# Last expert pair's gate and up weights loaded in quarters, with part of the final expert's gate-up product moved earlier on the tensor engine

A Trainium2 kernel in raw Bass, reviewed for correctness before it was run.

## The reference

~~~python
import jax, jax.numpy as jnp
from jax import lax
import numpy as np
D_MODEL = 2048
BATCH = 1
SEQ = 256
DEPTH = 1
DEC_BATCH = 8
DEC_SEQ = 4
PAST_LEN = 2048
PAGE_SIZE = 128
D_MIX = D_MODEL
D_CONV = D_MIX // 2
D_POOL = D_MIX - D_CONV
CONV_HEADS = 8
CONV_WIDTH = 31
POOL_WINDOWS = (2, 4, 8, 16)
N_POOL_GROUPS = len(POOL_WINDOWS)
POOL_GROUP_DIM = D_POOL // N_POOL_GROUPS
POOL_MAX_W = max(POOL_WINDOWS)
N_EXPERT_GROUPS = 4
EXPERTS_PER_GROUP = 8
N_EXPERTS = N_EXPERT_GROUPS * EXPERTS_PER_GROUP
TOP_K_IN_GROUP = 2
D_EXPERT = 512
PROJ_COLS = 2 * D_CONV + D_POOL
EPS = 1e-6
kernel_name = "hymba_conv_pool_hiermoe_step"
def rmsnorm(x, g):
    xf = x.astype(jnp.float32)
    y = xf * lax.rsqrt(jnp.mean(xf * xf, axis=-1, keepdims=True) + EPS)
    return (y * g.astype(jnp.float32)).astype(x.dtype)
def layernorm(x, g, b):
    xf = x.astype(jnp.float32)
    mu = jnp.mean(xf, axis=-1, keepdims=True)
    var = jnp.mean(jnp.square(xf - mu), axis=-1, keepdims=True)
    y = (xf - mu) * lax.rsqrt(var + EPS)
    return (y * g.astype(jnp.float32) + b.astype(jnp.float32)).astype(x.dtype)
def conv_mixer(v, gate, buf, w_dw, b_dw, ln_g, ln_b):
    a = v * jax.nn.sigmoid(gate)
    ext = jnp.concatenate([buf.astype(a.dtype), a], axis=1)
    y = lax.conv_general_dilated(
        ext, w_dw[:, None, :], window_strides=(1,), padding='VALID',
        dimension_numbers=('NWC', 'WIO', 'NWC'), feature_group_count=D_CONV)
    y = layernorm(y + b_dw, ln_g, ln_b)
    return jax.nn.silu(y), ext[:, -(CONV_WIDTH - 1):]
def pool_mixer(u, buf, pos0, w_pool, pool_scale):
    B, T, _ = u.shape
    P = POOL_MAX_W - 1
    ext = jnp.concatenate([buf.astype(u.dtype), u], axis=1)
    c = jnp.cumsum(ext.astype(jnp.float32), axis=1)
    c = jnp.pad(c, ((0, 0), (1, 0), (0, 0)))
    pos = pos0 + jnp.arange(T, dtype=jnp.float32)
    means = []
    for g, w in enumerate(POOL_WINDOWS):
        sl = slice(g * POOL_GROUP_DIM, (g + 1) * POOL_GROUP_DIM)
        s = c[:, P + 1:P + 1 + T, sl] - c[:, P + 1 - w:P + 1 - w + T, sl]
        cnt = jnp.minimum(pos + 1.0, float(w))
        means.append(s / cnt[None, :, None])
    mean = jnp.concatenate(means, axis=-1)
    s = (mean - u.astype(jnp.float32)).astype(u.dtype)
    s = s.reshape(B, T, N_POOL_GROUPS, POOL_GROUP_DIM)
    out = jnp.einsum('btgc,gcd->btgd', s, w_pool).reshape(B, T, D_POOL) * pool_scale
    return out, ext[:, -P:]
def hier_moe(h, w_rg, b_rg, w_re, b_re, w_gate, w_up, w_down):
    B, T, D = h.shape
    hf = h.reshape(-1, D)
    N = hf.shape[0]
    glog = (hf @ w_rg).astype(jnp.float32) + b_rg.astype(jnp.float32)
    gprob = jax.nn.softmax(glog, axis=-1)
    g_sel = jnp.argmax(glog, axis=-1)
    p_g = jnp.take_along_axis(gprob, g_sel[:, None], axis=-1)
    elog = ((hf @ w_re).astype(jnp.float32) + b_re.astype(jnp.float32)).reshape(N, N_EXPERT_GROUPS, EXPERTS_PER_GROUP)
    elog_sel = jnp.take_along_axis(elog, g_sel[:, None, None], axis=1)[:, 0]
    top_v, top_i = lax.top_k(elog_sel, TOP_K_IN_GROUP)
    w_top = jax.nn.softmax(top_v, axis=-1) * p_g
    expert_id = g_sel[:, None] * EXPERTS_PER_GROUP + top_i
    gates = jnp.sum(jax.nn.one_hot(expert_id, N_EXPERTS, dtype=jnp.float32) * w_top[..., None], axis=1)
    y = jnp.zeros((N, D), jnp.float32)
    for e in range(N_EXPERTS):
        a = jax.nn.silu(hf @ w_gate[e]) * (hf @ w_up[e])
        y = y + gates[:, e:e + 1] * (a @ w_down[e]).astype(jnp.float32)
    return y.astype(h.dtype).reshape(B, T, D)
def layer(x, pos0, conv_buf, pool_buf, g_mix, w_in, w_dw, b_dw, ln_g, ln_b, w_pool, pool_scale, w_out,
          g_ffn, w_rg, b_rg, w_re, b_re, w_gate, w_up, w_down):
    h = rmsnorm(x, g_mix)
    p = h @ w_in
    v, gate, u = p[..., :D_CONV], p[..., D_CONV:2 * D_CONV], p[..., 2 * D_CONV:]
    yc, new_conv = conv_mixer(v, gate, conv_buf, w_dw, b_dw, ln_g, ln_b)
    yp, new_pool = pool_mixer(u, pool_buf, pos0, w_pool, pool_scale)
    x = x + jnp.concatenate([yc, yp], axis=-1) @ w_out
    x = x + hier_moe(rmsnorm(x, g_ffn), w_rg, b_rg, w_re, b_re, w_gate, w_up, w_down)
    return x, new_conv, new_pool
def setup_inputs(seed: int = 0) -> dict:
    key = jax.random.key(seed)
    ks = jax.random.split(key, 24)
    f = jnp.float32
    nrm = lambda k, shape, s: jax.random.normal(k, shape, f) * s
    return {
        "x_prompt": nrm(ks[0], (BATCH, SEQ, D_MODEL), 1.0),
        "x_sample": nrm(ks[1], (DEC_BATCH, DEC_SEQ, D_MODEL), 1.0),
        "state_conv": nrm(ks[2], (DEPTH, DEC_BATCH, CONV_WIDTH - 1, D_CONV), 0.5),
        "state_pool": nrm(ks[3], (DEPTH, DEC_BATCH, POOL_MAX_W - 1, D_POOL), 1.0),
        "g_mix": 1.0 + nrm(ks[4], (DEPTH, D_MODEL), 0.02),
        "w_in": nrm(ks[5], (DEPTH, D_MODEL, PROJ_COLS), D_MODEL ** -0.5),
        "w_dw": nrm(ks[6], (DEPTH, CONV_WIDTH, D_CONV), CONV_WIDTH ** -0.5),
        "b_dw": nrm(ks[7], (DEPTH, D_CONV), 0.02),
        "ln_g": 1.0 + nrm(ks[8], (DEPTH, D_CONV), 0.02),
        "ln_b": nrm(ks[9], (DEPTH, D_CONV), 0.02),
        "w_pool": nrm(ks[10], (DEPTH, N_POOL_GROUPS, POOL_GROUP_DIM, POOL_GROUP_DIM), POOL_GROUP_DIM ** -0.5),
        "pool_scale": 1.0 + nrm(ks[11], (DEPTH, D_POOL), 0.1),
        "w_out": nrm(ks[12], (DEPTH, D_MIX, D_MODEL), 0.5 * D_MIX ** -0.5),
        "g_ffn": 1.0 + nrm(ks[13], (DEPTH, D_MODEL), 0.02),
        "w_rg": nrm(ks[14], (DEPTH, D_MODEL, N_EXPERT_GROUPS), D_MODEL ** -0.5),
        "b_rg": nrm(ks[15], (DEPTH, N_EXPERT_GROUPS), 0.01),
        "w_re": nrm(ks[16], (DEPTH, D_MODEL, N_EXPERTS), D_MODEL ** -0.5),
        "b_re": nrm(ks[17], (DEPTH, N_EXPERTS), 0.01),
        "w_gate": nrm(ks[18], (DEPTH, N_EXPERTS, D_MODEL, D_EXPERT), D_MODEL ** -0.5),
        "w_up": nrm(ks[19], (DEPTH, N_EXPERTS, D_MODEL, D_EXPERT), D_MODEL ** -0.5),
        "w_down": nrm(ks[20], (DEPTH, N_EXPERTS, D_EXPERT, D_MODEL), D_EXPERT ** -0.5),
        "g_final": 1.0 + nrm(ks[21], (D_MODEL,), 0.02),
    }
def reference(x_prompt, x_sample, state_conv, state_pool, g_mix, w_in, w_dw, b_dw, ln_g, ln_b, w_pool,
              pool_scale, w_out, g_ffn, w_rg, b_rg, w_re, b_re, w_gate, w_up, w_down, g_final):
    xp, xs = x_prompt, x_sample
    conv_p, conv_s, pool_p, pool_s = [], [], [], []
    for l in range(DEPTH):
        wl = (g_mix[l], w_in[l], w_dw[l], b_dw[l], ln_g[l], ln_b[l], w_pool[l], pool_scale[l], w_out[l],
              g_ffn[l], w_rg[l], b_rg[l], w_re[l], b_re[l], w_gate[l], w_up[l], w_down[l])
        zc = jnp.zeros((xp.shape[0], CONV_WIDTH - 1, D_CONV), xp.dtype)
        zp = jnp.zeros((xp.shape[0], POOL_MAX_W - 1, D_POOL), xp.dtype)
        xp, ncp, npp = layer(xp, 0, zc, zp, *wl)
        xs, ncs, nps = layer(xs, PAST_LEN, state_conv[l], state_pool[l], *wl)
        conv_p.append(ncp); conv_s.append(ncs); pool_p.append(npp); pool_s.append(nps)
    y_prompt = rmsnorm(xp, g_final)
    y_sample = rmsnorm(xs, g_final)
    return (y_prompt, y_sample, jnp.stack(conv_p), jnp.stack(conv_s), jnp.stack(pool_p), jnp.stack(pool_s))
_drawn_inputs = setup_inputs
def setup_inputs(seed=0):
    import zlib
    import numpy as np
    out = dict(_drawn_inputs(seed))
    spreads = {}
    factors = {'ln_g': 3.552, 'b_rg': 68.228, 'g_final': 21.127, 'ln_b': 10.268, 'b_re': 6.452}
    for name, (base, spread) in spreads.items():
        noise = np.random.default_rng([zlib.crc32(name.encode()), seed]).standard_normal(out[name].shape)
        drawn = base * np.exp(spread * noise) if base else spread * noise
        out[name] = __import__('jax').numpy.asarray(drawn.astype(out[name].dtype))
    for name, factor in factors.items():
        out[name] = (out[name] * factor).astype(out[name].dtype)
    return out
~~~

## The kernel before

This version passed the check below.

Parts that the change does not touch are left out, as marked.

~~~python
import concourse.bass as bass
from concourse import mybir
from contextlib import ExitStack
F32 = mybir.dt.float32
I32 = mybir.dt.int32
ALU = mybir.AluOpType
ACT = mybir.ActivationFunctionType
AXX = mybir.AxisListType.X
P = 128
D = 2048
KT = D // P
SEQ, NSEQ, SLEN = 256, 8, 4
NS = NSEQ * SLEN
NTOK = SEQ + NS
TS = (128, 128, 32)
T0 = (0, 128, 256)
TT = len(TS)
LANDING = (2, 0, 1)
assert sum(TS) == NTOK and T0[2] == SEQ and TS[2] == NS
QC = D // 4
CT = 8
DC = CT * P
W, HC = 31, 30
PERC = 2 * W + 4
HP = 15
AEXT = HC + NTOK
ULINE = HP + SEQ + NSEQ * (HP + SLEN)
SM0 = HP + SEQ
NE, NG, EG = 32, 4, 8
FE = 512
NR = NG + NE
EPS = 1e-6
BIG = 1e30
BLK = 64
CAP = 64
OVP = (2 * NTOK // CAP + 1) // 2
PAIRS = NE // 2
NBLK = 2 * (PAIRS + OVP)
PAD = 4096
AWAKE_START = (7, 4, 2)
AWAKE_SCALE = 8
HISTB = (4, 6, 7, 5, 4, 6)
AWAKE_ROUTE = (4, 2)
ROWB = (2, 3, 4, 0, 1)
SELB = (0, 1, 7, 0)
PARTB = ((0, 1, 6, 7), (4, 5, 2, 3))
GU_WORDS = KT * 2 * FE
WD_WORDS = (FE // P) * D
O_HT = 0
O_UL = O_HT + KT * NTOK
O_HIST = O_UL + CT * ULINE
O_ST = O_HIST + CT * NSEQ * HC
O_PROW = O_ST + CT * NTOK
O_AW = O_PROW + DC
O_HW = O_AW + 2 * AEXT
O_ACC = O_HW + 2 * NSEQ * (HC + SLEN)
O_VW = O_ACC + 2 * NTOK
O_SG = O_VW + 2 * NTOK
assert O_SG + 2 * NTOK <= GU_WORDS and CT * NTOK <= GU_WORDS - O_AW
O_MIX = GU_WORDS
O_WDR = O_MIX + CT * NTOK
O_WS = O_HIST
assert 4 * ULINE <= CT * NSEQ * HC
O_YC = O_MIX + KT * NTOK
O_AK = O_YC + CT * NTOK
AK = HC + NS
UK = HP + NS
O_UK = O_AK + CT * AK
assert 3 * TT * P <= 4 * NTOK and 4 * TT * NBLK <= KT * NR and D // 2 <= 4 * NTOK
assert D <= CT * NTOK and O_YC <= GU_WORDS + 3 * D
assert O_UK + CT * UK <= GU_WORDS + WD_WORDS
WSLOT = KT * 2 * P
# ... lines 73 to 87 left out
def hybrid_decoder_step(nc, x_prompt, x_sample, state_conv, state_pool, g_mix, w_in, w_dw, b_dw, ln_g, ln_b,
# ... lines 89 to 91 left out
    with ctx:
        def sb(name, shape, dt=F32):
            return ctx.enter_context(nc.sbuf_tensor(name, shape, dt))
        def sem(name):
            return ctx.enter_context(nc.semaphore(name))
        yexp_dram = nc.dram_tensor("expert_rows", [NTOK * 4, D // 2], F32).ap()
# ... lines 98 to 173 left out
        ps = [ctx.enter_context(nc.psum_tensor(f"bank{b}", [P, 512], F32)) for b in range(8)]
        def words(t, off, n, parts=P):
            return t[0:parts, off:off + n]
        def dyn(t, off, n, parts=P):
            return t[0:parts, bass.DynSlice(off, n)]
        nmean, lnv, lnr, lnt = (words(lns, a * NTOK, NTOK) for a in range(4))
        ylast = words(lns, 0, D // 2)
# ... lines 181 to 197 left out
        strow = words(arena, O_HT, 2 * DC, AK).rearrange("p (a c) -> p a c", a=2)
        wgu = words(arena, 0, GU_WORDS).rearrange("p (c g k f) -> p c g k f", c=2, g=2, k=8)
        wdn = [[words(arena, GU_WORDS + 2 * h * D, 2 * D) for h in range(2)],
               [words(xT, 0, 2 * D), words(stage, 2 * D, 2 * D)]]
        wgu_first = words(stage, D, D).rearrange("p (g k f) -> p g k f", g=2, k=2)
        wsl = [words(stage, a * WSLOT, WSLOT).rearrange("p (k c) -> p k c", k=KT) for a in range(2)]
        xgT = words(stage, 0, D).rearrange("p (k s) -> p k s", k=KT)
        xTk = xT[:, :].rearrange("p (k t) -> p k t", k=KT)
        x1p = x1r[:, :, :].rearrange("r t (k p) -> r t p k", k=KT)
# ... lines 207 to 212 left out
        lastP = words(wr, NTOK, 2 * P).rearrange("p (m c) -> p m c", m=2)
        wdr = words(arena, O_WDR, DC, W)
        diag = words(x1w, 0, TT * P).rearrange("p (t c) -> p t c", t=TT)
        ohw = words(x1w, 0, 2 * TT * P).rearrange("p (c s) -> p c s", c=2 * TT)
        hot = words(x1w, 2 * TT * P, TT * P).rearrange("p (t s) -> p t s", t=TT)
        hot0 = words(x1w, 0, TT * P).rearrange("p (t s) -> p t s", t=TT)
        ohb = words(wr, 0, 2 * TT * NBLK).rearrange("p (c s) -> p c s", c=2 * TT)
        ohg = words(wr, 2 * TT * NBLK, 2 * TT * NBLK).rearrange("p (c s) -> p c s", c=2 * TT)
        lastT = words(wr, 0, NTOK)
        last_hot = [words(x1w, c * TT * P, TT * P).rearrange("p (t s) -> p t s", t=TT) for c in range(2)]
        logT = words(x1w, 2 * NTOK, NTOK, BLK + NR)
        sq_sum = words(x1w, 0, 2 * NTOK).rearrange("p (j t) -> p j t", j=2)
        sq_pair = [words(ysb[:, s, :], 0, 2 * NTOK).rearrange("p (j t) -> p j t", j=2) for s in range(2)]
        wr3 = wr[:, :].rearrange("p (k c) -> p k c", k=KT)
        wdT3 = wdT[:, :].rearrange("p (j w) -> p j w", j=CT)
        pgm, pgf, pbd, plg, plb, pps = (pvT[:, a:b] for a, b in ((0, 16), (16, 32), (32, 40), (40, 48), (48, 56), (56, 64)))
        x_in = [sem(f"x_in{t}") for t in range(TT)]
        pv_in = sem("pv_in")
        gfp_in = sem("gfp_in")
        wdr_in = sem("wdr_in")
        st_in = sem("st_in")
        wr_in = sem("wr_in")
        bias_in = sem("bias_in")
        gfin_in = sem("gfin_in")
        half_in = sem("half_in")
        slot_in = [sem(f"slot_in{a}") for a in range(2)]
        first_in = sem("first_in")
        gu_in = [sem(f"gu_in{c}") for c in range(2)]
        wd_in = [[sem(f"wd_in{s}{h}") for h in range(2)] for s in range(2)]
        st_out = sem("st_out")
        old_out = sem("old_out")
        y_out = [sem(f"y_out{s}") for s in range(2)]
        fin_out = sem("fin_out")
        prod_ready = sem("prod_ready")
        const_ready = sem("const_ready")
        pool_chain = sem("pool_chain")
        work_ready = sem("work_ready")
        keep_ready = sem("keep_ready")
        s_ready = sem("s_ready")
        dcur_ready = sem("dcur_ready")
        ysb_free = [sem(f"ysb_free{s}") for s in range(2)]
        scattered = sem("scattered")
        waited = sem("waited")
        zero_ready = sem("zero_ready")
        zero_out = sem("zero_out")
        yg_in = [[sem(f"yg_in{t}{c}") for c in range(2)] for t in range(2)]
        yq_in = [sem(f"yq_in{c}") for c in range(2)]
        act_over = sem("act_over")
        rest_zero = sem("rest_zero")
        x1n_ready = sem("x1n_ready")
        x1q_ready = sem("x1q_ready")
        squared2 = sem("squared2")
        total_mm = sem("total_mm")
        token_ready = sem("token_ready")
        pvT_mm = sem("pvT_mm")
# ... lines 268 to 285 left out
        xgT_mm = sem("xgT_mm")
        gu_used = sem("gu_used")
        at_mm = sem("at_mm")
        wd_used = sem("wd_used")
# ... lines 290 to 349 left out
        wpool = w_pool[0].rearrange("g (a p) d -> p (g a) d", p=P)
        wgate = w_gate[0].rearrange("e (p k) f -> p e k f", p=P)
        wup = w_up[0].rearrange("e (p k) f -> p e k f", p=P)
        wdown = w_down[0].rearrange("e (h p j) d -> p e h j d", h=2, j=2)
        xs_rows = x_sample.rearrange("b t d -> (b t) d")
        COL = 2 * P
        @block.sync
        def _(sp):
# ... lines 358 to 367 left out
            for c in range(4):
                sp.wait_ge(vg_mm if c < 2 else u_mm, 14 + 2 * c if c < 2 else 2 * c - 2)
                sp.dma_start(wsl[c % 2], win[:, :, 2 * DC + (3 - c) * COL:2 * DC + (4 - c) * COL]).then_inc(slot_in[c % 2], 16)
            sp.wait_ge(u_mm, 6)
            sp.dma_start(wsl[0][:, 0:CT, :], wpool).then_inc(slot_in[0], 16)
            def load_gu(e, c, g, s=0):
                k = 2 if s == 1 and c == 0 else 8 * c
                w = (wgate, wup)[g][:, bass.DynSlice(e, 1), k:8 * c + 8, :].rearrange("p o k f -> p (o k f)")
                sp.dma_start(wgu[:, c, g, k - 8 * c:8, :].rearrange("p k f -> p (k f)"), w).then_inc(gu_in[c], 16)
            def load_first(e):
                for g, src in ((0, wgate), (1, wup)):
                    w = src[:, bass.DynSlice(e, 1), 0:2, :].rearrange("p o k f -> p (o k f)")
                    sp.dma_start(wgu_first[:, g, :, :].rearrange("p k f -> p (k f)"), w).then_inc(first_in, 16)
            def load_wd_part(e, s, h, j):
                w = wdown[:, bass.DynSlice(e, 1), h, j, :].rearrange("p o d -> p (o d)")
# ... lines 383 to 386 left out
            for c in range(8):
                if c == 0:
                    sp.wait_ge(u_mm, CT)
                elif c == 1:
                    sp.wait_ge(wp_mm, CT)
                else:
                    sp.wait_ge(o_mm, 2 * c - 2)
                sp.dma_start(wsl[(c + 1) % 2], wout[:, :, c * COL:(c + 1) * COL]).then_inc(slot_in[(c + 1) % 2], 16)
                if c == 1:
                    sp.wait_ge(st_out, 16 * 4)
                    sp.wait_ge(old_out, 16 * 2)
                if c in (1, 3, 4, 5):
                    load_gu(0, *((0, 0), (0, 1), (1, 0), (1, 1))[(1, 3, 4, 5).index(c)])
                if c == 6:
                    sp.wait_ge(mix_ready, CT)
                    load_wd_part(0, 0, 1, 1)
            sp.wait_ge(o_mm, KT - 2)
            load_wd_part(1, 1, 1, 0)
            load_wd_part(1, 1, 1, 1)
            sp.wait_ge(o_mm, KT)
            load_first(1)
            for h, j in ((0, 0), (0, 1), (1, 0)):
                load_wd_part(0, 0, h, j)
            for j in range(2):
                sp.wait_ge(row_mm, 2 * TT * (j + 1))
                load_wd_part(1, 1, 0, j)
            def gate_up(e, n, s):
                for c in range(2):
                    sp.wait_ge(gu_used, 4 * n + 2 * c - 2)
                    for g in range(2):
                        load_gu(e, c, g, s)
            def first_gate_up(e, n):
                sp.wait_ge(gu_used, 4 * n - 7)
                load_first(e)
            def down(e, n, s):
                for h in range(2):
                    sp.wait_ge(wd_used, 4 * n + 2 * h - 6)
                    load_wd(e, s, h)
            def next_weights(e):
                gate_up(e, e, 1)
                down(e + 1, e + 1, 0)
                gate_up(e + 1, e + 1, 0)
                first_gate_up(e + 2, e + 2)
            with sp.Fori(0, PAIRS - 2) as i:
                next_weights(2 * i + 1)
                down(2 * i + 3, 2 * i + 3, 1)
            next_weights(NE - 3)
            gate_up(NE - 1, NE - 1, 1)
            down(NE - 1, NE - 1, 1)
            sp.wait_ge(over_ready, 1)
            n_over = sp.value_load(eid_i[0:1, 2 * OVP:2 * OVP + 1], min_val=0, max_val=2 * OVP)
            with sp.If(n_over > 0):
                with sp.Fori(0, OVP) as j:
                    for s in range(2):
                        e = sp.value_load(eid_i[0:1, bass.DynSlice(2 * j + s, 1)], min_val=0, max_val=NE - 1)
                        if s == 1:
                            first_gate_up(e, NE + 2 * j + 1)
                        gate_up(e, NE + 2 * j + s, s)
                        down(e, NE + 2 * j + s, s)
                    for s in range(2):
                        sp.wait_ge(y_out[s], 16 * (PAIRS + j) + 16 - 16 * s)
                        sp.sem_inc(scattered, 1)
            by_token = yexp_dram.rearrange("(t c) d -> t (c d)", c=4)
            for h in range(2):
                sp.wait_ge(wd_in[1][h], 16 * (PAIRS - 1) + 32)
            sp.wait_ge(zero_out, 16)
            for s in range(2):
                sp.wait_ge(y_out[s], 16 * (PAIRS - s))
            sp.wait_ge(gu_used, 4 * (NE - 1) + 2)
            for t in range(2):
                for c in range(2):
                    sp.dma_start(yg[:, t, c, :], by_token[T0[t]:T0[t] + P, c * D:(c + 1) * D]).then_inc(yg_in[t][c], 16)
            sp.wait_ge(gu_used, 4 * NE)
            for c in range(2):
                sp.dma_start(yq[:, c, :], by_token[SEQ:NTOK, c * D:(c + 1) * D].rearrange("t (q d) -> q t d", q=4)).then_inc(yq_in[c], 16)
# ... lines 462 to 474 left out
        def _(pe):
            def stay_awake(n, bank=1):
                for _ in range(n):
                    pe.matmul(ps[bank][:, 0:P], ones[:, :], ones[:, :], start=True, stop=True)
            pe.wait_ge(const_ready, 2)
            for i, t in enumerate(LANDING):
# ... lines 481 to 493 left out
            for t in range(TT):
                last = pe.matmul(ps[4][:, T0[t]:T0[t] + TS[t]], ones[0:TS[t], :], diag[0:TS[t], t, 0:TS[t]], start=True, stop=True)
            last.then_inc(rbc_mm, 1)
            def taps_and_states():
# ... lines 498 to 516 left out
            def dense(bank, a, cc, rhs, order=range(KT), late=None, each=None, between=None):
                for n, k in enumerate(order):
                    if each:
                        pe.wait_ge(each, k + 1)
                    if late and n == KT // 2:
                        pe.wait_ge(*late)
                    if between and n == KT // 2:
                        between()
                    last = pe.matmul(ps[bank][:, 0:NTOK], wsl[a][:, k, cc * P:(cc + 1) * P], rhs[:, k, :],
                                     start=(n == 0), stop=(n == KT - 1))
                return last
            pe.wait_ge(half_in, 16)
            for cc in range(2):
                dense(cc, 0, cc, hT, late=(slot_in[0], 16) if cc == 0 else None, each=hT_ready if cc == 0 else None).then_inc(vg_mm, 1)
            taps_and_states()
            pe.wait_ge(slot_in[1], 16)
# ... lines 533 to 543 left out
            def channel_sum(bank, parts):
                for j in range(2):
                    last = pe.matmul(ps[bank][:, 0:NTOK], ones[:, :], parts[:, j, :], start=(j == 0), stop=(j == 1))
                return last
            def pool_inputs(m):
                c, r = m % 2, m // 2
                pe.wait_ge(slot_in[c], 16 * (5 + r))
                if r == 0:
                    pe.wait_ge(v_evac if c == 0 else g_evac, CT)
                else:
                    pe.wait_ge(u_evac[c], 2)
                for cc in range(2):
# ... lines 556 to 590 left out
            def router(n):
                for j in range(2):
                    pe.wait_ge(x1_ready[j], n + 1)
                    last = pe.matmul(ps[5][BLK * j:BLK * j + NR, 0:NTOK], wr3[:, 2 * n + j, :], xTk[:, 2 * n + j, :],
                                     start=False, stop=(n == KT // 2 - 1))
                return last
            def square_sums(parts):
                for part in parts:
                    for t in range(TT):
                        pe.matmul(ps[7][0:TS[t], t:t + 1], part[:, T0[t]:T0[t] + TS[t]], ones[:, 0:1], start=False, stop=False)
            def first_squares():
                pe.matmul(ps[7][:, 0:TT], zero[:, :], ones[:, 0:TT], start=True, stop=False)
                pe.wait_ge(sq_added, KT // 2 - 1)
                pe.wait_ge(x1_squared, KT // 2)
# ... lines 605 to 613 left out
            for n in range(KT):
                a = 1 - n % 4 // 2
                if n % 2 == 0:
                    pe.wait_ge(slot_in[a], 16 * (n // 4) + (16 * 7 if a else 16 * 8))
                if n >= 2:
                    pe.wait_ge(x1_ready[n % 2], n // 2)
                if n == 0:
                    dense(0, a, 0, mixT, order=pooled_first, late=(mix_ready, CT)).then_inc(o_mm, 1)
                    pe.wait_ge(st_ready, 4)
                    pe.wait_ge(wrs_ready, 1)
                    pe.matmul(ps[5][:, 0:NTOK], zero[:, :], mixT[:, 0, :], start=True, stop=False)
                else:
                    dense(n % 2, a, n % 2, mixT, between=first_squares if n == KT - 1 else None).then_inc(o_mm, 1)
                if n >= 2 and n % 2 == 0:
                    router(n // 2 - 1)
            token_rows(0)
            router(KT // 2 - 1).then_inc(router_mm, 1)
            pe.wait_ge(x1_squared, KT // 2 + 1)
            square_sums((sq_pair[1][:, 1, :],))
            pe.matmul(ps[7][:, 0:TT], zero[:, :], ones[:, 0:TT], start=False, stop=True).then_inc(norm_mm, 1)
            token_rows(1)
            token_rows(2)
            pe.wait_ge(both_ready, 1)
            pe.wait_ge(logT_ready, 1)
            for t in range(TT):
                last = pe.matmul(ps[6][0:TS[t], t * NR:(t + 1) * NR], logT[:, T0[t]:T0[t] + TS[t]], both[0:BLK + NR, :], start=True, stop=True)
            last.then_inc(logit_mm, 1)
            for i in range(3, 4 * TT):
                token_rows(i)
            for n, oh in enumerate((oh1, oh2)):
                pe.wait_ge(pick_ready, n + 1)
                pe.matmul(ps[6][:, 0:TT * NE], earlier[:, :], oh[:, :, :].rearrange("p t e -> p (t e)"), start=(n == 0), stop=False)
                for b in range(TT - 1):
                    last = pe.matmul(ps[6][:, (b + 1) * NE:TT * NE].rearrange("p (t e) -> p t e", e=NE), ones[:, :],
                                     oh[:, b:b + 1, :].to_broadcast([P, TT - 1 - b, NE]), start=False, stop=(n == 1 and b == TT - 2))
                if n == 0:
                    stay_awake(AWAKE_ROUTE[0], 5)
            last.then_inc(rank_mm, 1)
            for n, oh in enumerate((oh1, oh2)):
                for b in range(TT):
                    last = pe.matmul(ps[5][:, 0:NE], ones[0:TS[b], :], oh[0:TS[b], b, :], start=(n == 0 and b == 0), stop=(n == 1 and b == TT - 1))
            last.then_inc(rank_mm, 1)
            stay_awake(AWAKE_ROUTE[1], 7)
            pe.wait_ge(row_evac, 4 * TT)
            pe.wait_ge(rest_zero, 2)
            def select(m, b):
                if b == 0:
                    pe.wait_ge(hot_ready, m + 1)
                if b == 3:
                    pe.wait_ge(xgT_ready, 4 * m + 1)
                for k in range(4 * b, 4 * b + 4):
                    for t in range(TT):
                        last = pe.matmul(ps[SELB[b]][:, (k % 4) * P:(k % 4 + 1) * P], x1r[:, t, k * P:(k + 1) * P], hot[:, t, :],
                                         start=(t == 0), stop=(t == TT - 1))
                last.then_inc(xgT_mm, 1)
            def pair(i, first=False, ahead=True, last=False):
                for s in range(2):
                    n = 2 * i + s
                    for c in range(4):
                        if first and s == 0:
                            for b in ((0, 1), (), (2, 3), ())[c]:
                                select(0, b)
                        if s == 0:
                            pe.wait_ge(xgT_ready, 4 * i + c + 1)
                        if c % 2 == 0:
                            pe.wait_ge(gu_in[c // 2], 32 * n + 32)
                        if s == 1 and c == 0:
                            pe.wait_ge(first_in, 32 * i + 32)
                        for k in range(4 * c, 4 * c + 4):
                            w = wgu_first[:, :, k, :] if s == 1 and k < 2 else wgu[:, k // 8, :, k % 8, :]
                            for h in range(2):
                                mm = pe.matmul(ps[4 + s][BLK * h:BLK * (h + 1), :], xgT[:, k, BLK * s:BLK * (s + 1)],
                                                 w[:, :, 256 * h:256 * (h + 1)], start=(k == 0), stop=(k == KT - 1))
                        mm.then_inc(gu_used, 1)
                    if first and s == 1:
                        pe.wait_ge(dst_ready, 2)
                    if ahead:
                        for b in ((0,), (1, 2, 3))[s] if first else (2 * s, 2 * s + 1):
                            select(i + 1, b)
                    if last and s == 0:
                        pe.wait_ge(last_ready, 1)
                        for t in range(TT):
                            ins = pe.transpose(ps[7][:, T0[t]:T0[t] + TS[t]], last_hot[0][0:TS[t], t, :], ident[0:TS[t], 0:TS[t]])
                        ins.then_inc(last_mm, 1)
                    pe.wait_ge(a_ready, n + 1)
                    for j in range(2):
                        mm = pe.transpose(ps[6][:, j * P:(j + 1) * P], a_sb[:, j * P:(j + 1) * P], ident[:, :])
                    mm.then_inc(at_mm, 1)
                    pe.wait_ge(aT_ready, n + 1)
                    def down(q, m):
                        half, j = q // 2, q % 2
                        for h in range(2):
                            mm = pe.matmul(ps[2 + m][BLK * h:BLK * (h + 1), :],
                                           aT[:, j * P + BLK * half:j * P + BLK * (half + 1)],
                                           wdn[s][half][:, j * D + 1024 * h + 512 * m:j * D + 1024 * h + 512 * (m + 1)],
                                           start=(q == 0), stop=(q == 3))
                        return mm
                    if last and s == 1:
                        for m in range(2):
                            for q in range(4):
                                if m == 0 and q % 2 == 0:
                                    pe.wait_ge(wd_in[s][q // 2], 16 * i + 32)
                                mm = down(q, m)
                                if m == 1:
                                    mm.then_inc(wd_used, 1)
                                elif q == 3:
                                    mm.then_inc(last_down, 1)
                    else:
                        for q in range(4):
                            if q % 2 == 0:
                                pe.wait_ge(wd_in[s][q // 2], 16 * i + 32)
                            down(q, 0)
                            down(q, 1).then_inc(wd_used, 1)
                    if first and s == 0:
                        pe.wait_ge(oh_ready, 1)
                        for c in range(2 * TT):
                            pe.matmul(ps[7][:, 0:NBLK], ohw[0:TS[c % TT], c, :], ohb[0:TS[c % TT], c, :], start=(c == 0), stop=(c == 2 * TT - 1))
                        for c in range(2 * TT):
                            mm = pe.matmul(ps[7][:, BLK:BLK + NBLK], ohw[0:TS[c % TT], c, :], ohg[0:TS[c % TT], c, :], start=(c == 0), stop=(c == 2 * TT - 1))
                        mm.then_inc(tab_mm, 1)
            pair(0, first=True)
            with pe.Fori(1, PAIRS - 1) as i:
                pair(i)
            pe.wait_ge(over_ready, 1)
            n_over = pe.value_load(eid_i[0:1, 2 * OVP:2 * OVP + 1], min_val=0, max_val=2 * OVP)
            pair(PAIRS - 1, ahead=False, last=True)
            with pe.If(n_over > 0):
                with pe.Fori(0, OVP) as j:
                    for b in range(4):
                        select(PAIRS + j, b)
                    pair(PAIRS + j, ahead=False)
            pe.wait_ge(lastT_ready, 1)
            for t in range(2):
                if t == 1:
                    pe.wait_ge(act_over, 1)
                    pe.wait_ge(first_sum, 1)
                    pe.wait_ge(yg_in[1][1], 16)
                for m in range(2):
                    for h in range(2 * t):
                        d0 = 1024 * h + 512 * m
                        pe.matmul(ps[PARTB[t][2 * m + h]][:, :], ident[:, :], yg[:, t, 1, d0:d0 + 512], start=True, stop=False)
                    pe.wait_ge((y0_ready, y1_ready)[m], NE)
                    for h in range(2):
                        pe.matmul(ps[PARTB[t][2 * m + h]][:, :], lastT[BLK * h:BLK * (h + 1), T0[t]:T0[t] + P],
                                  ylast[BLK * h:BLK * (h + 1), 512 * m:512 * (m + 1)], start=(t == 0), stop=True).then_inc(part_mm, 1)
            pe.wait_ge(yq_in[1], 16)
            pe.wait_ge(part_added, 1)
            pe.matmul(ps[0][:, :], ident[:, :], yq[:, 1, :], start=True, stop=False)
            for m in range(2):
                ins = pe.matmul(ps[0][:, :], lastP[:, m, :], ylast[:, 512 * m:512 * (m + 1)], start=False, stop=(m == 1))
            ins.then_inc(part_mm, 1)
            pe.wait_ge(token_ready, 1)
            pe.wait_ge(squared2, 1)
            pe.wait_ge(part_added, 2)
            pe.matmul(ps[1][:, 0:TT], same_token[:, :], ssb[:, :], start=True, stop=True).then_inc(total_mm, 1)
        @block.scalar
        def _(act):
            vecs = ((g_mix, 0, 16), (g_ffn, 16, 32), (b_dw, 32, 40), (ln_g, 40, 48), (ln_b, 48, 56), (pool_scale, 56, 64))
# ... lines 772 to 870 left out
            for q in range(4):
                act.copy(x1q[NS * q:NS * (q + 1), :].rearrange("r (p k) -> r p k", k=KT), x1p[0:NS, 2, 32 * q:32 * (q + 1), :]).then_inc(x1q_ready, 1)
            def pair(i, first=False, last=False):
                for s in range(2):
                    n = 2 * i + s
                    if not (last and s == 1):
                        act.wait_ge(ysb_free[s], i + 1)
                    act.wait_ge(gu_used, 4 * n + 4)
                    act.activation(sl_sb[:, :], ps[4 + s][:, 0:256], ACT.Silu).then_inc(sl_ready, 1)
                    act.wait_ge(at_mm, n + 1)
                    act.copy(aT[:, :], ps[6][:, 0:256]).then_inc(aT_ready, 1)
                    if first and s == 0:
                        act.wait_ge(dst_ready, 2)
                    if last and s == 1:
                        act.wait_ge(zero_out, 16)
                        act.wait_ge(last_down, 1)
                        act.activation(ylast[:, 0:512], ps[2][:, :], ACT.Copy, scale=dyn(wslot, n, 1)).then_inc(y0_ready, 1)
                        act.wait_ge(wd_used, 4 * n + 4)
                        act.activation(ylast[:, 512:1024], ps[3][:, :], ACT.Copy, scale=dyn(wslot, n, 1)).then_inc(y1_ready, 1)
                    else:
                        act.wait_ge(wd_used, 4 * n + 4)
                        act.activation(ysb[:, s, 0:512], ps[2][:, :], ACT.Copy, scale=dyn(wslot, n, 1)).then_inc(y0_ready, 1)
            pair(0, first=True)
            with act.Fori(1, PAIRS - 1) as i:
                pair(i)
            act.wait_ge(over_ready, 1)
            n_over = act.value_load(eid_i[0:1, 2 * OVP:2 * OVP + 1], min_val=0, max_val=2 * OVP)
            pair(PAIRS - 1, last=True)
            with act.If(n_over > 0):
                with act.Fori(0, OVP) as j:
                    pair(PAIRS + j)
            act.activation(preload[:, :], ones[:, 0:1], ACT.Sqrt).then_inc(act_over, 1)
            act.copy(x1n.rearrange("r (p k) -> r p k", k=KT), x1p[:, 1, :, :]).then_inc(x1n_ready, 1)
# ... lines 904 to 906 left out
            for t in range(2):
                for c, to in ((0, ss), (1, ssp)):
                    act.wait_ge(part_added, 4 * t + 4 if c else 4 * t + 3)
                    act.activation(yg[:, t, 1, c * (D // 2):(c + 1) * (D // 2)], yg[:, t, 0, c * (D // 2):(c + 1) * (D // 2)],
                                   ACT.Square, accum_out=to[:, t:t + 1]).then_inc(act_chain, 1)
# ... lines 912 to 917 left out
        def _(dve):
# ... lines 919 to 943 left out
            for k in range(KT):
                if k % 4 == 0:
                    dve.wait_ge(xT_ready, 4 * (TT - 1) + k // 4 + 1)
                dve.scalar_tensor_tensor(out=hT[:, k, :], in0=xTk[:, k, :], scalar=pgm[:, k:k + 1], in1=ps[4][:, 0:NTOK],
                                         op0=ALU.mult, op1=ALU.mult).then_inc(hT_ready, 1)
            dve.tensor_tensor(both[:, :], ident[:, 0:NR], ident[:, BLK:BLK + NR], ALU.add).then_inc(both_ready, 1)
            with dve.Fori(0, 4) as g:
                for cc in range(2):
# ... lines 952 to 955 left out
                for w in range(W):
                    for cc in range(2):
                        src, dst = aw[:, cc, w:w + SEQ], acc[:, cc, 0:SEQ]
                        fin = dyn(arena, O_YC + (2 * g + cc) * NTOK, SEQ)
                        if w == 0:
                            ins = dve.tensor_scalar(dst, src, wdw[:, cc, 0:1], wdw[:, cc, W:W + 1], ALU.mult, ALU.add)
                        else:
                            dve.wait_ge(conv_chain, PERC * g + 2 * w + cc - 1)
                            ins = dve.scalar_tensor_tensor(out=(fin if w == W - 1 else dst), in0=src, scalar=wdw[:, cc, w:w + 1],
                                                           in1=dst, op0=ALU.mult, op1=ALU.add)
                        ins.then_inc(conv_chain, 1)
# ... lines 967 to 995 left out
            def add_squares(n):
                dve.wait_ge(x1_squared, n + 1)
                if n == 1:
                    dve.tensor_tensor(sq_sum, sq_pair[0], sq_pair[1], ALU.add).then_inc(sq_added, 2)
                else:
                    dve.wait_ge(sq_added, n)
                    dve.tensor_tensor(sq_sum, sq_sum, sq_pair[n % 2], ALU.add).then_inc(sq_added, 1)
            for n in range(KT):
                dve.wait_ge(o_mm, n + 1)
                dve.tensor_tensor(xTk[:, n, :], ps[n % 2][:, 0:NTOK], xTk[:, n, :], ALU.add).then_inc(x1_ready[n % 2], 1)
                if n >= 4 and n % 2 == 0:
                    add_squares(n // 2 - 1)
            dve.wait_ge(router_mm, 1)
            dve.tensor_copy(logT, ps[5][0:BLK + NR, 0:NTOK]).then_inc(logT_ready, 1)
            dve.wait_ge(norm_mm, 1)
            dve.tensor_scalar(va[:, :], ps[7][:, 0:TT], 1.0 / D, EPS, ALU.mult, ALU.add).then_inc(act_in, 1)
# ... lines 1012 to 1019 left out
            gl = lg[:, :, 0:NG]
            def over(a, n):
                return a.to_broadcast([P, TT, n])
            link(dve.tensor_reduce(g1[:, :, :], gl, AXX, ALU.max))
            dve.tensor_tensor(r4[:, :, :], gl, over(g1[:, :, :], NG), ALU.subtract).then_inc(act_in, 1)
            dve.wait_ge(act_in, 3)
            dve.wait_ge(const_ready, 3)
            iota4 = iof[:, None, 0:NG].to_broadcast([P, TT, NG])
            iota32 = iof[:, None, 0:NE].to_broadcast([P, TT, NE])
            def first(onehot, values, top, tmp, n, iota, mark=ALU.is_equal):
                link(dve.tensor_tensor(tmp, values, over(top, n), ALU.is_equal))
                link(dve.scalar_tensor_tensor(out=tmp, in0=tmp, scalar=-64.0, in1=iota, op0=ALU.mult, op1=ALU.add))
                link(dve.tensor_reduce(ix[:, :, :], tmp, AXX, ALU.min))
# ... lines 1033 to 1105 left out
            def results_table():
# ... lines 1107 to 1125 left out
                dve.wait_ge(tab_mm, 1)
                dve.tensor_copy(wslot[:, :], ps[7][:, BLK:BLK + NBLK]).then_inc(dst_ready, 1)
                dve.tensor_scalar(dst_i[:, :], ps[7][:, 0:NBLK], half[:, :], float(PAD), ALU.add, ALU.add).then_inc(dst_ready, 1)
            def rest_of_routing():
# ... lines 1130 to 1156 left out
            def last_one_hot():
# ... lines 1158 to 1161 left out
                link(dve.tensor_tensor(last_hot[0][:, :, 0:BLK], last_hot[0][:, :, 0:BLK], last_hot[1][:, :, 0:BLK], ALU.add))
                dve.tensor_copy(last_hot[0][:, :, BLK:P], last_hot[0][:, :, 0:BLK]).then_inc(last_ready, 1)
                link(dve.memset(lastP, 0.0))
            def pair(i, first=False, ahead=True, last=False):
                for s in range(2):
                    n = 2 * i + s
# ... lines 1168 to 1234 left out
        def _(pool):
# ... lines 1236 to 1317 left out
            def scatter_rows(rows, at, done):
                pool.indirect_dma_start(out=yexp_dram, out_offset=bass.IndirectOffsetOnAxis(ap=at, axis=0),
                                        in_=rows, in_offset=None, bounds_check=4 * NTOK - 1, oob_is_err=False).then_inc(done, 16)
            def scatter(i, last=False, over=False):
                for s in range(2):
                    n = 2 * i + s
# ... lines 1324 to 1327 left out
                    if not (isinstance(i, int) and i == 0):
                        pool.wait_ge(y_out[s], 16 * i - 16 * (s if over else 0))
                    pool.sem_inc(ysb_free[s], 1)
                    if isinstance(i, int) and i == 0:
# ... lines 1332 to 1351 left out
_INS = ["x_prompt", "x_sample", "state_conv", "state_pool", "g_mix", "w_in", "w_dw", "b_dw", "ln_g", "ln_b", "w_pool",
        "pool_scale", "w_out", "g_ffn", "w_rg", "b_rg", "w_re", "b_re", "w_gate", "w_up", "w_down", "g_final"]
_OUTS = [(1, SEQ, D), (NSEQ, SLEN, D), (1, 1, HC, DC), (1, NSEQ, HC, DC), (1, 1, HP, DC), (1, NSEQ, HP, DC)]
def kernel(**inputs):
# ... lines 1356 to 1361 left out
    for name in _INS:
        a = _np.ascontiguousarray(inputs[name])
        arrays[f"in_{name}_dram"] = a
        args.append(nc.dram_tensor(f"in_{name}_dram", a.shape, _mybir.dt.from_np(a.dtype), kind="ExternalInput").ap())
    for i, shape in enumerate(_OUTS):
        args.append(nc.dram_tensor(f"out_{i}_dram", shape, _mybir.dt.float32, kind="ExternalOutput").ap())
# ... lines 1368 to 1371 left out
~~~

## The change

The change shortens the end of the expert loop. For the last pair (experts 30 and 31), the gate and up weights arrive in four quarters, each with its own semaphore, so each transfer can start once the previous expert has used that quarter and the matmuls can start on the first one that lands. The first two contraction rows of expert 31, already held in `wgu_first`, are multiplied while the tensor engine would otherwise wait for expert 30's activation. The overflow pairs keep the old path, with `gu_in` targets lowered because experts 30 and 31 no longer raise it.

~~~diff
--- before.py
+++ after.py
@@ -236,8 +236,9 @@
         gfin_in = sem("gfin_in")
         half_in = sem("half_in")
         slot_in = [sem(f"slot_in{a}") for a in range(2)]
         first_in = sem("first_in")
+        quarter_in = [sem(f"quarter_in{c}") for c in range(4)]
         gu_in = [sem(f"gu_in{c}") for c in range(2)]
         wd_in = [[sem(f"wd_in{s}{h}") for h in range(2)] for s in range(2)]
         st_out = sem("st_out")
         old_out = sem("old_out")
@@ -414,8 +415,14 @@
                 for c in range(2):
                     sp.wait_ge(gu_used, 4 * n + 2 * c - 2)
                     for g in range(2):
                         load_gu(e, c, g, s)
+            def gate_up_quarters(e, n, s):
+                for c, k0, k1 in ((0, 2 * s, 4), (0, 4, 8), (1, 8, 12), (1, 12, 16)):
+                    sp.wait_ge(gu_used, 4 * n - 4 + k1 // 4)
+                    for g in range(2):
+                        w = (wgate, wup)[g][:, e:e + 1, k0:k1, :].rearrange("p o k f -> p (o k f)")
+                        sp.dma_start(wgu[:, c, g, k0 - 8 * c:k1 - 8 * c, :].rearrange("p k f -> p (k f)"), w).then_inc(quarter_in[k1 // 4 - 1], 16)
             def first_gate_up(e, n):
                 sp.wait_ge(gu_used, 4 * n - 7)
                 load_first(e)
             def down(e, n, s):
@@ -429,10 +436,13 @@
                 first_gate_up(e + 2, e + 2)
             with sp.Fori(0, PAIRS - 2) as i:
                 next_weights(2 * i + 1)
                 down(2 * i + 3, 2 * i + 3, 1)
-            next_weights(NE - 3)
-            gate_up(NE - 1, NE - 1, 1)
+            gate_up(NE - 3, NE - 3, 1)
+            down(NE - 2, NE - 2, 0)
+            gate_up_quarters(NE - 2, NE - 2, 0)
+            first_gate_up(NE - 1, NE - 1)
+            gate_up_quarters(NE - 1, NE - 1, 1)
             down(NE - 1, NE - 1, 1)
             sp.wait_ge(over_ready, 1)
             n_over = sp.value_load(eid_i[0:1, 2 * OVP:2 * OVP + 1], min_val=0, max_val=2 * OVP)
             with sp.If(n_over > 0):
@@ -665,27 +675,31 @@
                     for t in range(TT):
                         last = pe.matmul(ps[SELB[b]][:, (k % 4) * P:(k % 4 + 1) * P], x1r[:, t, k * P:(k + 1) * P], hot[:, t, :],
                                          start=(t == 0), stop=(t == TT - 1))
                 last.then_inc(xgT_mm, 1)
-            def pair(i, first=False, ahead=True, last=False):
+            def rows_by_gate_up(s, k0, k1):
+                for k in range(k0, k1):
+                    w = wgu_first[:, :, k, :] if s == 1 and k < 2 else wgu[:, k // 8, :, k % 8, :]
+                    for h in range(2):
+                        mm = pe.matmul(ps[4 + s][BLK * h:BLK * (h + 1), :], xgT[:, k, BLK * s:BLK * (s + 1)],
+                                       w[:, :, 256 * h:256 * (h + 1)], start=(k == 0), stop=(k == KT - 1))
+                return mm
+            def pair(i, first=False, ahead=True, last=False, over=False):
                 for s in range(2):
                     n = 2 * i + s
                     for c in range(4):
                         if first and s == 0:
                             for b in ((0, 1), (), (2, 3), ())[c]:
                                 select(0, b)
                         if s == 0:
                             pe.wait_ge(xgT_ready, 4 * i + c + 1)
-                        if c % 2 == 0:
-                            pe.wait_ge(gu_in[c // 2], 32 * n + 32)
-                        if s == 1 and c == 0:
+                        if last:
+                            pe.wait_ge(quarter_in[c], 32 * s + 32)
+                        elif c % 2 == 0:
+                            pe.wait_ge(gu_in[c // 2], 32 * n + (-32 if over else 32))
+                        if s == 1 and c == 0 and not last:
                             pe.wait_ge(first_in, 32 * i + 32)
-                        for k in range(4 * c, 4 * c + 4):
-                            w = wgu_first[:, :, k, :] if s == 1 and k < 2 else wgu[:, k // 8, :, k % 8, :]
-                            for h in range(2):
-                                mm = pe.matmul(ps[4 + s][BLK * h:BLK * (h + 1), :], xgT[:, k, BLK * s:BLK * (s + 1)],
-                                                 w[:, :, 256 * h:256 * (h + 1)], start=(k == 0), stop=(k == KT - 1))
-                        mm.then_inc(gu_used, 1)
+                        rows_by_gate_up(s, 2 if last and s == 1 and c == 0 else 4 * c, 4 * c + 4).then_inc(gu_used, 1)
                     if first and s == 1:
                         pe.wait_ge(dst_ready, 2)
                     if ahead:
                         for b in ((0,), (1, 2, 3))[s] if first else (2 * s, 2 * s + 1):
@@ -694,8 +708,10 @@
                         pe.wait_ge(last_ready, 1)
                         for t in range(TT):
                             ins = pe.transpose(ps[7][:, T0[t]:T0[t] + TS[t]], last_hot[0][0:TS[t], t, :], ident[0:TS[t], 0:TS[t]])
                         ins.then_inc(last_mm, 1)
+                        pe.wait_ge(first_in, 32 * i + 32)
+                        rows_by_gate_up(1, 0, 2)
                     pe.wait_ge(a_ready, n + 1)
                     for j in range(2):
                         mm = pe.transpose(ps[6][:, j * P:(j + 1) * P], a_sb[:, j * P:(j + 1) * P], ident[:, :])
                     mm.then_inc(at_mm, 1)
@@ -740,9 +756,9 @@
             with pe.If(n_over > 0):
                 with pe.Fori(0, OVP) as j:
                     for b in range(4):
                         select(PAIRS + j, b)
-                    pair(PAIRS + j, ahead=False)
+                    pair(PAIRS + j, ahead=False, over=True)
             pe.wait_ge(lastT_ready, 1)
             for t in range(2):
                 if t == 1:
                     pe.wait_ge(act_over, 1)
~~~

## The check

The check is the build for the chip, then a run in the instruction-level simulator with its race detector on. The run must end, and the outputs must be finite and agree with the reference within bounds. The ways it can end:

A. it passes
B. a data race: two accesses to the same memory (SBUF, PSUM or DRAM) that nothing orders, a PSUM bank conflict among them
C. a semaphore race: a wait that different increments can meet, or an increment or clear that is not ordered with a wait and can change what the wait sees
D. deadlock or hang: instructions wait on each other for ever, whether the build finds the cycle, the simulator stops, or the run times out
E. NaN or inf turns up in an output or on the way
F. wrong values: finite, but they differ from the reference by more than the check allows
G. a read of memory that was never written or still holds another tile's data, or an access out of bounds
H. the build refuses the kernel: no space, an operand or instruction that the hardware rules do not allow, or a check of the builder such as low-precision accumulation
I. the chip stops the program with an error

## The review, before the run

**`wgu` reuse, the riskiest part.** `gate_up_quarters` waits for `gu_used >= 4 * n - 4 + k1 // 4`. PE raises `gu_used` four times per expert, so after quarter c of expert n it reads 4n+c+1.
- For n=30 the waits are 117 to 120, one for each finished quarter of expert 29.
- For n=31 they are 121 to 124, one for each finished quarter of expert 30.
- Each quarter is rewritten only after its last reader. Earlier DMA writes are ordered too, because PE waited on `gu_in` or `quarter_in` before those reads.
- The slices match the reader: `k0 - 8 * c:k1 - 8 * c` gives 0:4 (2:4 for s=1), 4:8, 0:4 and 4:8. PE reads `wgu[:, k // 8, :, k % 8, :]`.

**`quarter_in` counts.** Two DMAs of 16 per quarter give 32 for expert 30 and 64 for expert 31. PE waits for `32 * s + 32`. Expert 31's transfer into a quarter is issued only after `gu_used` shows that PE passed the wait for 32. Later increments therefore cannot meet an earlier wait.

**`gu_in` counts.** Experts 0 to 29 leave 960 on each semaphore. The first overflow expert (n=32) waits for 32·32−32 = 992, and the next for 1024. Both match 960 plus 32 per expert. Only the overflow call passes `over=True`.

**`first_in` and `wgu_first`.** Sixteen odd experts give 512, and the moved wait asks for 32·15+32 = 512. `first_gate_up(31, 31)` waits for 117, when expert 29's quarter 0 has been read. The overflow reload for n=33 waits for 125, which is expert 31's quarter 0. PE issues that after the early rows and completes matmuls in order. Overflow's first `first_in` target is 544, which is correct.

**PSUM bank 5.** This place deserves the least trust. `rows_by_gate_up(1, 0, 2)` now opens expert 31's group before PE waits for expert 30's activation. The last readers of bank 5 are the Silu and the multiply of expert 29. PE waited for `a_ready >= 30` in pair 14, before that expert's transposes, so both reads should be over. The multiply itself is in omitted lines, but the unchanged pipeline relies on the same chain. Meanwhile ScalarE and VectorE read bank 4 for expert 30.

**Accumulation.** `start=(k == 0)` fires once for each h. The two h outputs lie on different quadrants, 0–63 and 64–127, so neither clears the other; the Trainium skill's PSUM page gives the clear as one bank by the quadrants written. The work in between goes to banks 6, 2 and 3. Quarter 0 then resumes at k=2 with start false. Every k is covered once and in the same order, so numerics do not move.

**`xgT`.** The early rows read `xgT[:, 0:2, 64:128]` after all four `xgT_ready` waits of pair 15. The last pair has `ahead=False`, so no selection for a later pair runs before those reads.

**Deadlock.** SP issues expert 30's quarters, the first rows of 31, the quarters of 31, then its down weights. The early PE wait on `first_in` needs only `gu_used` up to 120, already reached. Quarters of 31 need 121 to 124, which PE reaches from transfers already issued. `down(31, 31, 1)` waits for 118 and 120 on `wd_used`, which expert 29 supplies.

**Tail.** `yg` still waits for `gu_used` 126 and `yq` for 128. Those values still mean that expert 31 has consumed its first half and all its quarters.

**Build.** `e:e + 1` yields the same size-one dimension as `DynSlice(e, 1)`, and folding it mirrors `load_gu`. Runs are 8 KiB per partition at most, below those of `load_gu`. Four more semaphores should fit in the 256 on the core, of which some are reserved. The remaining doubt is a use of `gu_in` in lines not shown.

Chances: A 91%, B 3%, C 1%, D 2%, E 0.5%, F 1%, G 0.5%, H 1%, I 0%.
Forecast: A.

## The result

The version passed the check. It also gave the right result on a Trainium2 chip.

## An earlier try

An earlier version of this change failed with a semaphore race:

~~~text
SemaphoreRace: PE (I-1777) waits for semaphore $114 gu_in0 >= 992, which can be met by SP (I-227) (incremented it to 976), SP (I-228) (incremented it to 992) and also by SP (I-230) (incremented it to 1008), SP (I-231) (incremented it to 1024): on hardware the wait may pass after either.
~~~

From that version to this one:

~~~diff
--- before.py
+++ after.py
@@ -231,18 +231,19 @@
         gfp_in = sem("gfp_in")
         wdr_in = sem("wdr_in")
         st_in = sem("st_in")
         wr_in = sem("wr_in")
         bias_in = sem("bias_in")
         gfin_in = sem("gfin_in")
         half_in = sem("half_in")
         slot_in = [sem(f"slot_in{a}") for a in range(2)]
         first_in = sem("first_in")
+        quarter_in = [sem(f"quarter_in{c}") for c in range(4)]
         gu_in = [sem(f"gu_in{c}") for c in range(2)]
         wd_in = [[sem(f"wd_in{s}{h}") for h in range(2)] for s in range(2)]
         st_out = sem("st_out")
         old_out = sem("old_out")
         y_out = [sem(f"y_out{s}") for s in range(2)]
         fin_out = sem("fin_out")
         prod_ready = sem("prod_ready")
         const_ready = sem("const_ready")
         pool_chain = sem("pool_chain")
@@ -414,19 +415,19 @@
                 for c in range(2):
                     sp.wait_ge(gu_used, 4 * n + 2 * c - 2)
                     for g in range(2):
                         load_gu(e, c, g, s)
             def gate_up_quarters(e, n, s):
                 for c, k0, k1 in ((0, 2 * s, 4), (0, 4, 8), (1, 8, 12), (1, 12, 16)):
                     sp.wait_ge(gu_used, 4 * n - 4 + k1 // 4)
                     for g in range(2):
                         w = (wgate, wup)[g][:, e:e + 1, k0:k1, :].rearrange("p o k f -> p (o k f)")
-                        sp.dma_start(wgu[:, c, g, k0 - 8 * c:k1 - 8 * c, :].rearrange("p k f -> p (k f)"), w).then_inc(gu_in[c], 16)
+                        sp.dma_start(wgu[:, c, g, k0 - 8 * c:k1 - 8 * c, :].rearrange("p k f -> p (k f)"), w).then_inc(quarter_in[k1 // 4 - 1], 16)
             def first_gate_up(e, n):
                 sp.wait_ge(gu_used, 4 * n - 7)
                 load_first(e)
             def down(e, n, s):
                 for h in range(2):
                     sp.wait_ge(wd_used, 4 * n + 2 * h - 6)
                     load_wd(e, s, h)
             def next_weights(e):
                 gate_up(e, e, 1)
@@ -686,21 +687,21 @@
                 for s in range(2):
                     n = 2 * i + s
                     for c in range(4):
                         if first and s == 0:
                             for b in ((0, 1), (), (2, 3), ())[c]:
                                 select(0, b)
                         if s == 0:
                             pe.wait_ge(xgT_ready, 4 * i + c + 1)
                         if last:
-                            pe.wait_ge(gu_in[c // 2], 32 * (NE - 2) + 64 * s + 32 * (c % 2 + 1))
+                            pe.wait_ge(quarter_in[c], 32 * s + 32)
                         elif c % 2 == 0:
-                            pe.wait_ge(gu_in[c // 2], 32 * n + (96 if over else 32))
+                            pe.wait_ge(gu_in[c // 2], 32 * n + (-32 if over else 32))
                         if s == 1 and c == 0 and not last:
                             pe.wait_ge(first_in, 32 * i + 32)
                         rows_by_gate_up(s, 2 if last and s == 1 and c == 0 else 4 * c, 4 * c + 4).then_inc(gu_used, 1)
                     if first and s == 1:
                         pe.wait_ge(dst_ready, 2)
                     if ahead:
                         for b in ((0,), (1, 2, 3))[s] if first else (2 * s, 2 * s + 1):
                             select(i + 1, b)
                     if last and s == 0:
~~~

## Which parts matter

Each of these was run through the same check:

- the change without its part at lines 678 to 687 (from `if c % 2 == 0:`) of the kernel before: deadlocked ("DeadlockException: Deadlock detected! / simulate(): machine quiescent with 51 timeline(s) still parked — deadlock: /   core 0 I-1777: parked on DeviceAcquire { device: Engine { engine: PE, component: WAIT_STAGE }, role: OTHER, parts: DeviceParts { mask: 65535, mode: 0 } }")

## Why

**One semaphore per quarter.** This is the place the runs decide. Experts 0 to 29 leave each `gu_in` at 30·32 = 960. The earlier try let both quarters of a half raise the same `gu_in[c]`, and PE waited for `32 * (NE - 2) + 64 * s + 32 * (c % 2 + 1)`. For expert 30's quarter 0 that is 960+32 = 992, the value in the tool message.

Nothing ordered quarter 1 after that wait. `sp.wait_ge(gu_used, 4 * n - 4 + k1 // 4)` asks only for 118 there, which expert 29's second quarter supplies. All four transfers could be in flight, so 992 could be made up of increments from either quarter. The detector listed them: 976 and 992, then 1008 and 1024. The Trainium skill's DMA page describes this case: when transfers in flight share a semaphore, a later one's completions can fill an earlier one's count.

In this version each quarter raises `quarter_in[k1 // 4 - 1]`. Two transfers give 32 for expert 30 and 64 for expert 31. Expert 31's transfer into quarter c waits for `gu_used` 121+c. PE raises that only after expert 30's quarter c, behind its wait for 32. So no later increment can meet the earlier wait.

**PE must wait on what SP raises.** In the run without the changed PE block, the old `pe.wait_ge(gu_in[c // 2], 32 * n + 32)` stands before expert 30's first gate-up matmuls and asks for 992. By count, SP has left `gu_in` at 960 and raises `quarter_in` for experts 30 and 31. Any later `gu_in` increment comes only in the overflow branch.

In code order, SP issues expert 30's quarters and then waits for `gu_used` 121 before expert 31's first quarter. PE's increment to 121 comes after its own blocked wait. So PE waits for an increment that SP does not have before that point, and SP waits for PE. The run deadlocked with PE parked. The message names no semaphore, so the link to 992 rests on this count.

**Overwriting `wgu`.** Expert n's quarter c waits for `gu_used` 4n−3+c, which is the count after expert n−1's quarter c. One less in that wait would let a transfer overwrite a quarter PE may still be reading (not run).

**Bank 5 opened early.** `rows_by_gate_up(1, 0, 2)` starts expert 31's sum before expert 30's activation is awaited. PE had already waited for `a_ready` 30 in pair 14. The two halves h lie on partitions 0–63 and 64–127, so each `start=(k == 0)` clears only its own quadrants. Resuming at k=2 keeps every k once and in order. On a chip, starting at 2 without the early rows would add onto old sums (not run).

**`wgu_first`.** The early rows wait for `first_in` 512, which is sixteen loads of 32. An overflow reload waits for `gu_used` 125, which PE raises after those rows.

**Overflow.** `32 * n + (-32 if over else 32)` gives 992 for n=32, which is 960+32. Leaving +32 there would ask for 1056 and leave PE waiting (not run).

**Not settled.** Nothing shown says whether the check's inputs enter the overflow branch, so its counts rest on arithmetic. The multiply that reads bank 5 is in lines left out. No run isolates the early rows or the `gu_used` formula, and no timing is shown.

## On a chip

This version also gave the right result on a Trainium2 chip, so what stays open is how often that holds and whether the end of the loop became faster; nothing shown answers either. For the earlier try, a correct chip run would not have cleared the shared semaphore: the Trainium skill's DMA page says that engines finish independently and reports stale data on trn2 when transfers in flight shared one count.

## The review in hindsight

The forecast was right. The deciding step was the ordering of the two rounds on `quarter_in`: "Expert 31's transfer into a quarter is issued only after `gu_used` shows that PE passed the wait for 32." That property is what the earlier try lacked between two quarters of one half, and the review worked it out from 121+c against PE's increments. The base of 960 on `gu_in` was also worked out, which makes the overflow target of 992 correct and explains why PE must leave `gu_in` for the last pair.

The bank 5 argument named its unseen reader, leaned on the unchanged pipeline for it, and closed what it could with `a_ready >= 30`. No real flaw shows in the result.

## What to carry to other kernels

When a transfer is split into smaller pieces that are awaited one by one, give each piece that can be in flight at the same time its own semaphore. Otherwise find the line that holds back the later piece until the earlier piece has landed or the earlier wait has passed. When increments move to a new semaphore, recount every wait on the old one, including those in branches after the loop. A waiter left on the old semaphore hung the kernel in one run, and pieces sharing one count raced in another.
